# A change to a kernel

A Trainium2 kernel in Tile. Each change is traced through the code before it is run; then its result is given, and at the end why.

## The inputs

From the reference program:

~~~python
D_MODEL = 1024
BATCH = 1
SEQ = 512
DEPTH = 1
CTX_LEN = 256
GRID_W = 64
EPS = 1e-6
NEG_INF = -1e30
GDN_HEADS = 4
GDN_DK = 128
GDN_DV = 128
GDN_QKV = GDN_HEADS * (2 * GDN_DK + GDN_DV)
GDN_WIDTH = GDN_HEADS * GDN_DV
SHORT_CONV = 5
CHUNK = 64
ATT_HEADS = 8
ATT_KV_HEADS = 2
ATT_GROUP = ATT_HEADS // ATT_KV_HEADS
ATT_HD = 64
ATT_WIDTH = ATT_HEADS * ATT_HD
ATT_KV_WIDTH = ATT_KV_HEADS * ATT_HD
WINDOW = 128
ATT_BLOCK = 128
ROPE_BASE = 10000.0
AXIS_DIM = ATT_HD // 2
STATE_SIZES = (GDN_QKV, 2 * GDN_HEADS, 2 * GDN_HEADS, ATT_KV_WIDTH, ATT_KV_WIDTH)
REST_SIZES = (GDN_WIDTH, ATT_WIDTH, ATT_WIDTH, D_MODEL, D_MODEL)
N_STATE = GDN_QKV + 4 * GDN_HEADS + 2 * ATT_KV_WIDTH
N_IN = N_STATE + GDN_WIDTH + 2 * ATT_WIDTH + 2 * D_MODEL
DEPTH_2 = 2
PLE_DIM = 256
D_MIX = D_MODEL
MLA_HEADS = 8
MLA_NOPE = 64
MLA_ROPE = 32
MLA_V = 64
Q_LORA = 256
KV_LORA = 128
DIL_HEADS = 8
DIL_HEAD_DIM = 64
DIL_CONFIGS = ((128, 1), (512, 4), (2048, 16))
D_FF = 2816
NEG = -1e30
def setup_inputs(seed=0):
    out = dict(first_inputs(seed))
    for name, value in second_inputs(seed + 1).items():
        if name != "x":
            out[name + "_2"] = value
    return out
def setup_inputs(seed=0):
    import zlib
    import numpy as np
    out = dict(_drawn_inputs(seed))
    spreads = {}
    factors = {'ctx': 2.717,
     'norm_w': 8.0,
     'b_mod': 5.661,
     'a_log': 2.91,
     'gdn_norm_w': 26.702,
     'q_norm_w': 8.0,
     'k_norm_w': 8.0,
     'sink': 8.0,
     'q_norm_2': 58.76,
     'kv_norm_2': 29.912,
     'group_out_norm_2': 26.24,
     'norm_gains_2': 5.724}
    for name, (base, spread) in spreads.items():
        noise = np.random.default_rng([zlib.crc32(name.encode()), seed]).standard_normal(out[name].shape)
        drawn = base * np.exp(spread * noise) if base else spread * noise
        out[name] = jnp.asarray(drawn.astype(out[name].dtype))
    for name, factor in factors.items():
        out[name] = (out[name] * factor).astype(out[name].dtype)
    return out
~~~

## The kernel

This version passes the check below. Parts that the changes do not touch are left out, as marked.

~~~python
import math
from contextlib import ExitStack
import numpy as np
import concourse.bass as bass
import concourse.tile as tile
from concourse import mybir
F32 = mybir.dt.float32
F32R = mybir.dt.float32r
I32 = mybir.dt.int32
AF = mybir.ActivationFunctionType
ALU = mybir.AluOpType
AX = mybir.AxisListType
T = 512
D = 1024
EPS = 1e-6
HALVES = ((0, 256), (256, 512))
FF = 2816
NFF = FF // 128
PARTS = ((0, 8), (8, 15), (15, 22))
NEG = -1e30
class Kern:
    def __init__(self, tc, ctx, I, O):
# ... lines 23 to 31 stand in the diff
        nc = self.nc
        self.ident = self.const.tile([128, 128], F32, name="ident")
# ... lines 34 to 41 stand in the diff
        return self.psp.tile([128, 512], F32, name="ps" + kind, bufs={"n": 2, "g": 3, "x": 3}[kind])
    def wadd(self, p, n, r):
        self.wcyc = self.wcyc + [(p, n)] * n
        self.rcyc = self.rcyc + [(p, r)] * r
# ... lines 46 to 56 stand in the diff
        L = p.tile([128, 1024], F32R, name="wL", bufs=b)
        nc.scalar.activation(H[:, :n], raw[:, :n], AF.Copy)
        e = nc.vector if l == "v" else nc.gpsimd
        e.tensor_tensor(L[:, :n], raw[:, :n], H[:, :n].bitcast(F32), op=ALU.subtract)
        r = lambda t: t[:, :n].rearrange("p (k c) -> p k c", k=k)
        return r(H), r(L)
    def acc(self, ps, pairs, start=True, stop=True):
        m = len(pairs)
        for i, (l, r) in enumerate(pairs):
            self.nc.tensor.matmul(ps, lhsT=l, rhs=r, start=start and i == 0, stop=stop and i == m - 1)
    @staticmethod
    def fm(W, X, ks, kw0, c):
        out = []
        for k in ks:
            out += [(W[0][:, k - kw0, :], X[0][:, k, c[0]:c[1]]), (W[0][:, k - kw0, :], X[1][:, k, c[0]:c[1]]),
                    (W[1][:, k - kw0, :], X[0][:, k, c[0]:c[1]])]
        return out
    def split(self, H, L, src, h="a", l="v"):
        nc = self.nc
        if h == "a":
            nc.scalar.activation(H, src, AF.Copy)
        else:
            nc.vector.tensor_copy(H, src)
        e = nc.vector if l == "v" else nc.gpsimd
        e.tensor_tensor(L, src, H.bitcast(F32), op=ALU.subtract)
# ... lines 82 to 100 left out
        ps = self.ps("n")
# ... lines 102 to 107 left out
        ps = self.ps("n")
# ... lines 109 to 112 left out
    class SumSq:
        def __init__(self, K):
            self.K, self.a = K, None
        def add(self, src, scale=1.0):
            K, nc = self.K, self.K.nc
# ... lines 118 to 125 left out
        def rs(self, dim, nch, post=None, eps=EPS):
            K = self.K
            y, _ = K.rsq(K.sums([self.a], nch), nch, 1.0 / dim, eps, post)
            return K.bcast(y, nch)
    def scaled_split(self, H, L, src, gain, rsB, h="a", l="v"):
# ... lines 131 to 133 left out
        self.split(H, L, y, h, l)
    def prenorm(self, ss, c, gain):
        rsB = ss.rs(D, (c[1] - c[0]) // 128)
        for k in range(8):
            self.scaled_split(self.xnH[:, k, c[0]:c[1]], self.xnL[:, k, c[0]:c[1]], self.h[:, k, c[0]:c[1]],
                              gain[:, k:k + 1], rsB)
    def postnorm(self, ss, c, f, gain, post=None, out=None):
        nc = self.nc
        rsB = ss.rs(D, (c[1] - c[0]) // 128, post)
# ... lines 143 to 150 left out
            else:
                nc.vector.tensor_tensor(t, hk, t, op=ALU.add)
                nc.sync.dma_start(out[:, k, c[0]:c[1]], t)
        return s2
    def mods(self, p):
# ... lines 156 to 188 stand in the diff
        nc, I = self.nc, self.I
        xt = p.tile([128, 8, T], F32, name="xt")
        ct = p.tile([128, 8, 256], F32, name="ct")
        nc.sync.dma_start(xt, I["xT"])
        self.mods(p)
# ... lines 194 to 197 left out
        ps = self.ps("n")
        for i, (t, _, c) in enumerate(src):
# ... lines 200 to 205 left out
        rs, _ = self.rsq(ps[:, 0:12:2], 6, 1.0 / D, EPS)
        self.mod_cols(p, 1)
# ... lines 208 to 210 left out
        rx, rc = self.bcast(rs, 4), self.bcast(rs[:, 4:], 2)
        for t, col, r in ((xt, 0, rx), (ct, 1, rc)):
            for k in range(8):
                nc.vector.scalar_tensor_tensor(t[:, k], t[:, k], mg[:, k, col:col + 1], r, op0=ALU.mult, op1=ALU.mult)
        self.mod_cols(p, 0)
        for t, col, H, L in ((xt, 0, self.xnH, self.xnL), (ct, 1) + self.cx):
# ... lines 217 to 220 left out
    def state_tile(self, W, m=128, ctx=True):
        px = self.ps("g")
        self.acc(px[:m], self.fm(W, (self.xnH, self.xnL), range(8), 0, (0, T)))
        pc = None
        if ctx:
            pc = self.ps("n")
            self.acc(pc[:m, :256], self.fm(W, self.cx, range(8), 0, (0, 256)))
        return px, pc
    def gates(self, p):
        nc, I = self.nc, self.I
        px, pc = self.state_tile(self.w(I["wbd"], 8, 16), 16)
# ... lines 232 to 234 left out
        pt = self.ps("x")
# ... lines 236 to 241 left out
        th = t("bth")
        nc.scalar.activation(th, v[:, :, :8], AF.Tanh, scale=0.5)
        nc.vector.tensor_scalar(self.beta, th, 0.5, 0.5, op0=ALU.mult, op1=ALU.add)
# ... lines 245 to 274 left out
        pt = self.ps("x")
# ... lines 276 to 288 left out
    def conv_tile(self, p, px, pc, cw, dst):
# ... lines 290 to 298 left out
        th = p.tile([128, 772], F32, name="tA", bufs=3)[:, :n]
# ... lines 300 to 302 left out
        nc.scalar.activation(th, y, AF.Tanh, scale=0.5)
        nc.vector.scalar_tensor_tensor(dst, th, 1.0, y, op0=ALU.add, op1=ALU.mult)
# ... lines 305 to 307 left out
    def gdn_head(self, p, pe, h):
        nc, I = self.nc, self.I
# ... lines 310 to 324 left out
        px, pc = self.state_tile(self.w(I["wk"][h], 8, 128))
        self.conv_tile(pe, px, pc, cw[:, 1], kh)
        for ps, a, b in toks(kh):
            nc.scalar.activation(kT[:, a:b, :], ps[:, :128 * (b - a)].rearrange("p (c d) -> p c d", d=128), AF.Copy)
        sq = pe.tile([128, 772], F32, name="tA", bufs=3)[:, :768].rearrange("p (c d) -> p c d", d=128)
        nc.gpsimd.tensor_tensor(sq, kT, kT, op=ALU.mult)
        s6 = pe.tile([128, 6], F32, name="ks6")
        nc.vector.tensor_reduce(s6, sq, axis=AX.X, op=ALU.add)
        rs, nk = self.rsq(s6, 6, 0.25, EPS)
        rt = p.tile([128, 6], F32, name="rt", bufs=4)
        nc.vector.tensor_tensor(rt, rs, nk, op=ALU.mult)
        r2 = pe.tile([128, 6], F32, name="r2")
        nc.vector.scalar_tensor_tensor(r2, rs, 0.25, rs, op0=ALU.mult, op1=ALU.mult)
        bp = p.tile([128, 6, 2], F32, name="bp", bufs=4)
        nc.vector.tensor_tensor(bp, self.beta[:, :, h:h + 5:4], r2[:, :, None].to_broadcast([128, 6, 2]), op=ALU.mult)
        px, pc = self.state_tile(self.w(I["wv"][h], 8, 128))
        vh = pe.tile([128, 772], F32, name="tA", bufs=3)
        self.conv_tile(pe, px, pc, cw[:, 2], vh)
        for ps, a, b in toks(vh):
            for c in range(a, b):
                nc.scalar.activation(vT[:, c, :], ps[:, 128 * (c - a):128 * (c - a) + 128], AF.Copy, scale=rt[:, c:c + 1])
        px, _ = self.state_tile(self.w(I["wq"][h], 8, 128), ctx=False)
        self.conv_tile(pe, px, None, cw[:, 0], qh)
        sq = pe.tile([128, 772], F32, name="tA", bufs=3)[:, :T]
# ... lines 349 to 352 left out
    def gdn_systems(self, p, pc, pb, hp, hd):
        nc, I = self.nc, self.I
        C = pc.tile([128, 24, 128], F32, name="C", bufs=2)
        qk = p.tile([128, 2, 2, 4, 128], F32, name="qk", bufs=2)
        st = []
# ... lines 358 to 401 left out
        nc, I = self.nc, self.I
        A = p.tile([128, 1024], F32, name="big", bufs=3).rearrange("p (c d) -> p c d", d=32)
# ... lines 404 to 424 left out
    def gdn_inverse(self, p, C, dX):
# ... lines 426 to 430 left out
        for d in range(2):
            sl = slice(12 * d, 12 * d + 12)
# ... lines 433 to 438 left out
    def gdn_merge(self, p, C, Z, Y, d):
# ... lines 440 to 453 left out
        for i, (a, b) in enumerate(pairs):
# ... lines 455 to 458 left out
            if i == need:
# ... lines 460 to 462 left out
                nc.scalar.activation(Y[blk(b), 12 * d:12 * d + 12, blk(a % 2)], vy[blk(b)], AF.Copy, scale=-1.0)
        yield
        top, bot = (slice(0, 64), slice(64, 128)) if d == 0 else (slice(64, 128), slice(0, 64))
        for w in range(2):
# ... lines 467 to 471 left out
            nc.scalar.activation(Q2[bot], vq[bot], AF.Copy)
            yield
# ... lines 474 to 478 left out
            yield
    def gdn_steps(self, p, hd, st):
        nc = self.nc
        S = [None] * 8
        for step in range(6):
# ... lines 484 to 490 stand in the diff
                else:
                    c = step if d == 0 else 7 - step
                kc = H["kh"][:, self.chunk(c):self.chunk(c) + 128]
                g = 12 * d + 6 * hh + c
# ... lines 495 to 506 stand in the diff
                    nc.scalar.activation(vd, pb[:, :128], AF.Copy, scale=s["bpd"][:, c, :])
# ... lines 508 to 514 stand in the diff
                    eg = self.eg[:, c, s["r"]:s["r"] + 1]
                    if step < 4:
                        nc.scalar.activation(o, po[:, 128:256], AF.Copy)
                    else:
# ... lines 519 to 525 stand in the diff
                        nc.vector.tensor_copy(Sn, pn[:, :128])
# ... lines 527 to 532 stand in the diff
        for c in range(nch):
            nc.tensor.matmul(ps[:, 4 * c:4 * c + nh], lhsT=sq[:, 128 * c:128 * c + 128], rhs=self.hsel[:sq.shape[0], 0 if nh == 4 else 1, :nh],
                             start=True, stop=True)
        rs, _ = self.rsq(ps[:, :4 * nch].rearrange("p (c h) -> p c h", h=4)[:, :, :nh], nch * nh, 1.0 / 64, EPS)
        return rs
    def first(self, hctx):
        nc, I = self.nc, self.I
        with ExitStack() as fctx:
            self.fbp = self.pool(fctx, "fbp", 1)
            self.oacc = self.fbp.tile([128, 4, T], F32, name="oacc")
            self.eq = self.fbp.tile([128, 4, 4], F32, name="eq")
            self.rest = self.dram("rest", [24, 128, T])
# ... lines 545 to 557 stand in the diff
                        self.tables(p)
                        self.tri = self.fbp.tile([128, 2, 128], F32, name="tri")
                        nc.sync.dma_start(self.tri, I["k_tri"])
                        self.nmask = self.fbp.tile([128, 2, 128], F32, name="nmask")
                        nc.sync.dma_start(self.nmask, I["k_nmask"])
                        self.hsel = self.fbp.tile([128, 2, 4], F32, name="hsel")
# ... lines 564 to 566 left out
                    pe = self.pool(ectx, "early", 1, "right")
                    self.wadd(pe, 1, 1)
# ... lines 569 to 573 left out
                    with ExitStack() as gctx:
                        self.gates(self.pool(gctx, "gates", 1, "right"))
                    pw = self.pool(ectx, "winp", 1, "right")
                    ax = pw.tile([128, 2, T], F32, name="axt")
                    nc.sync.dma_start(ax, I["k_axial"])
                    hd = []
                    for h in range(4):
                        hd.append(self.gdn_head(gp, pe, h))
                        if h == 0:
                            self.win_kv(pw, pe, ax, KW, VW)
                        elif h < 3:
                            self.win_q(pw, ax, h - 1, QW)
                    self.wdrop(pe)
                self.late = self.pool(gdn, "late", 1)
                def rest():
                    for z in range(24):
                        W = self.w(I["wrest"][z], 8, 128, l="g")
                        ps, _ = self.state_tile(W, ctx=False)
                        t = self.late.tile([128, T], F32, name="stg", bufs=2)
                        nc.scalar.activation(t, ps, AF.Copy)
                        nc.sync.dma_start(self.rest[z], t)
                        yield
                with ExitStack() as sctx:
                    pc = self.pool(sctx, "gc", 1)
                    with ExitStack() as bctx:
                        pb = self.pool(bctx, "gbig", 1)
                        C, st, dC = zip(*[self.gdn_systems(self.late, pc, pb, hp, hd) for hp in range(2)])
                        dX = [self.gdn_blocks(pb, hp, dC[hp]) for hp in range(2)]
                    pi = self.pool(sctx, "ginv", 1)
                    Z, gens = zip(*[self.gdn_inverse(pi, C[hp], dX[hp]) for hp in range(2)])
                    for hp in range(2):
                        for s in st[hp]:
                            s["Z"] = Z[hp]
# ... lines 607 to 621 stand in the diff
        for nm in ("wkb", "wvb"):
            ps, pc = self.state_tile(self.w(I[nm], 8, 128))
            t = pe.tile([128, 772], F32, name="tA", bufs=3)[:, :768]
            nc.scalar.activation(t[:, :256], pc[:, :256], AF.Copy)
            nc.scalar.activation(t[:, 256:], ps, AF.Copy)
            raw.append(t)
        kraw, vraw = raw
        sq = pe.tile([128, 772], F32, name="tA", bufs=3)[:, :768]
        nc.scalar.activation(sq, kraw, AF.Square)
        rs = self.headnorm_rs(sq, 6, 2)
# ... lines 632 to 634 left out
        for z in range(2):
            nc.vector.tensor_copy(rx[:, :, 64 * z:64 * z + 64].rearrange("p c (h r) -> p c h r", h=2),
                                  rs.rearrange("p (c h) -> p c h", h=2)[:, :, :, None].to_broadcast([128, 6, 2, 32]))
        yk = p.tile([128, 768], F32, name="yk")
        for a, b in ((0, 4), (4, 6)):
            ps = self.ps("x")
            for c in range(a, b):
                nc.tensor.matmul(ps[:, 128 * (c - a):128 * (c - a) + 128], lhsT=rx[:, c], rhs=self.ident, start=True, stop=True)
            nc.vector.scalar_tensor_tensor(yk[:, 128 * a:128 * b], kraw[:, 128 * a:128 * b], kw, ps[:, :128 * (b - a)],
                                           op0=ALU.mult, op1=ALU.mult)
        def out(src, z, cols, n):
            H = p.tile([128, T], F32R, name="so_h", bufs=2)[:64, :n]
            L = p.tile([128, T], F32R, name="so_l", bufs=2)[:64, :n]
            self.split(H, L, src)
# ... lines 649 to 658 left out
        for c in range(6):
            ps = self.ps("x")
            nc.tensor.transpose(ps[:, :128], vraw[:, 128 * c:128 * c + 128], self.ident)
            self.v_out(p, ps[:, :128], VW[:, :, c, :], 2)
    def win_q(self, p, ax, g, QW):
        nc, I = self.nc, self.I
# ... lines 665 to 667 left out
        sq = []
        for z in range(2):
            ps, _ = self.state_tile(self.w(I["wqb"][2 * g + z], 8, 128), ctx=False)
# ... lines 671 to 673 left out
            sq.append(s)
        nc.gpsimd.tensor_tensor(sq[0], sq[0], sq[1], op=ALU.add)
        rs = self.headnorm_rs(sq[0], 4, 4).rearrange("p (c h) -> p c h", h=4)
        rx = p.tile([128, 6, 128], F32, name="rx")[:, :4]
        nc.vector.tensor_copy(rx.rearrange("p c (h r) -> p c h r", h=4), rs[:, :, :, None].to_broadcast([128, 4, 4, 32]))
        pb = self.ps("x")
        for c in range(4):
            nc.tensor.matmul(pb[:, 128 * c:128 * c + 128], lhsT=rx[:, c], rhs=self.ident, start=True, stop=True)
        for z in range(2):
            nc.vector.scalar_tensor_tensor(xs[:, z], xs[:, z], qw[:, z:z + 1], pb, op0=ALU.mult, op1=ALU.mult)
        o = self.rope_pair(p, xs[:, 0], xs[:, 1], ax[:, 0], ax[:, 1])
# ... lines 685 to 700 stand in the diff
            u = p.tile([128, T], F32, name="mu", bufs=2)
            nc.scalar.activation(u, t, AF.Tanh, scale=0.5)
# ... lines 703 to 777 stand in the diff
            self.split(yH[:, dm], yL[:, dm], t)
        ss = [self.SumSq(self) for _ in HALVES]
        ws = {}
        def tile_(dm, c):
            ps = self.ps("x" if dm % 2 else "g")
            n = c[1] - c[0]
            self.acc(ps[:, :n], self.fm(ws[dm], (yH, yL), range(8), 0, c))
            hk = self.h[:, dm, c[0]:c[1]]
            nc.vector.scalar_tensor_tensor(hk, ps[:, :n], gh[:, dm:dm + 1], hk, op0=ALU.mult, op1=ALU.add)
            for z, cc in enumerate(HALVES):
# ... lines 788 to 794 left out
        for z, c in enumerate(HALVES):
# ... lines 796 to 798 left out
        self.wdrop(p2)
    def win_scores(self, p, q, K, mk, sink, h):
        nc = self.nc
        sc = 64 ** -0.5
        den = p.tile([128, 4, 3], F32, name="wden", bufs=2)
        mn = p.tile([128, 4, 2], F32, name="wmn", bufs=2)
        rd = p.tile([128, 4], F32, name="wrd", bufs=2)
# ... lines 806 to 812 stand in the diff
            qi = q[:, 128 * i:128 * i + 128]
            self.acc(ps[:, :256], [(qi, K[:, z, :256]) for z in range(2)])
            self.acc(ps[:, 256:], [(qi, K[:, z, 256 + 128 * lo:512 + 128 * lo]) for z in range(2)])
            nc.vector.tensor_tensor_reduce(out=S[:, :512], in0=ps, in1=mk[:, 1 if i == 0 else 0], scale=-sc,
                                           scalar=sink[:, 1, h:h + 1], op0=ALU.add, op1=ALU.min, accum_out=mn[:, i, 0:1])
            m = mn[:, i, 0:1]
            n = 512
            if i in (1, 2):
                n = 640
                ps = self.ps("g")
                self.acc(ps[:, :128], [(qi, K[:, z, 384 + 128 * i:512 + 128 * i]) for z in range(2)])
                nc.vector.tensor_tensor_reduce(out=S[:, 512:], in0=ps[:, :128], in1=mk[:, 1, 384:], scale=-sc, scalar=m,
                                               op0=ALU.add, op1=ALU.min, accum_out=mn[:, i, 1:2])
                m = mn[:, i, 1:2]
            nc.scalar.activation(S[:, :n], S[:, :n], AF.Exp, bias=m, scale=-1.0, accum_out=den[:, i, 0:1])
            nc.scalar.activation(den[:, i, 1:2], sink[:, 0, h:h + 1], AF.Exp, bias=m)
            nc.vector.tensor_tensor(den[:, i, 2:3], den[:, i, 0:1], den[:, i, 1:2], op=ALU.add)
            nc.vector.reciprocal(rd[:, i:i + 1], den[:, i, 2:3])
            nc.gpsimd.tensor_tensor(S[:, :n], S[:, :n], rd[:, i:i + 1].to_broadcast([128, n]), op=ALU.mult)
        return Ss
    def win_values(self, p, Ss, V, o, odd):
        nc = self.nc
        seg = {0: (0, 0, 0, 4), 1: (1, 0, 0, 4), 2: (2, 0, 0, 2), 5: (2, 256, 2, 2), 3: (3, 0, 0, 3), 4: (4, 0, 1, 3)}
        used = (512, 512, 512, 384, 384)
# ... lines 837 to 853 stand in the diff
                nc.tensor.matmul(pv[:, 128 * i0:128 * (i0 + ni)], lhsT=V[:, j, :], rhs=pts[b][y][:, c0:c0 + 128 * ni],
                                 start=x == 0 and y == 0, stop=x == 5 and y == 1)
        lo, hi = slice(0, 64), slice(64, 128)
        mine, other = (hi, lo) if odd else (lo, hi)
        t = p.tile([128, T], F32, name="wpvt", bufs=1)
        nc.scalar.activation(t[mine], pv[other], AF.Copy)
        nc.vector.tensor_tensor(o[mine], pv[mine], t[mine], op=ALU.add)
    def ffn(self, l, j, g_out, g_next):
        nc, I = self.nc, self.I
        X = (self.xnH, self.xnL)
        with ExitStack() as ctx:
            p = self.pool(ctx, "ffn", 1)
            wx = self.pool(ctx, "wx", 1)
            self.wadd(wx, 4, 0)
# ... lines 868 to 870 left out
            def gu(W, ff, c):
                if ff not in A:
                    A[ff] = tuple(p.tile([128, T], F32R, name="a" + z, bufs=9) for z in "HL")
                pg, pu = self.ps("g"), self.ps("x")
                n = c[1] - c[0]
                self.acc(pg[:, :n], self.fm(W[0], X, range(8), 0, c))
                self.acc(pu[:, :n], self.fm(W[1], X, range(8), 0, c))
# ... lines 878 to 881 left out
                self.split(A[ff][0][:, c[0]:c[1]], A[ff][1][:, c[0]:c[1]], a, h="v")
            def gw(ff):
                return [self.w(I["gu"][l, j, ff, z], 8, 128) for z in range(2)]
            ss = [self.SumSq(self) for _ in HALVES]
# ... lines 886 to 939 left out
    def split_out(self, p, src, dsts, n=128, h="a", l="v"):
        H = p.tile([128, T], F32R, name="so_h", bufs=2)[:n]
        L = p.tile([128, T], F32R, name="so_l", bufs=2)[:n]
# ... lines 943 to 948 left out
    def head_scores(self, p, passes, mask, sc):
# ... lines 950 to 953 left out
        Ss = []
        for i in range(4):
# ... lines 956 to 958 left out
            S = p.tile([128, T], F32, name="S", bufs=8)[:, :n]
# ... lines 960 to 966 left out
    def head_values(self, p, Ss, V, o, odd):
        nc = self.nc
        seg = {0: (0, 0), 1: (1, 0), 3: (1, 384), 2: (2, 0)}
        PH, PL = [], []
        for b, (js, n) in enumerate((((0,), 512), ((1, 3), 512), ((2,), 256))):
            pt = self.ps("x")
            for j in js:
                for i in range(j, 4):
                    c0 = seg[j][1] + 128 * (i - j)
                    nc.tensor.transpose(pt[:, c0:c0 + 128], Ss[i][:, 128 * j:128 * j + 128], self.ident)
            H = p.tile([128, T], F32R, name="ptH", bufs=3)[:, :n]
            L = p.tile([128, T], F32R, name="ptL", bufs=3)[:, :n]
# ... lines 979 to 981 left out
        pv = self.ps("x")
# ... lines 983 to 994 left out
    def v_out(self, p, ps, dst, nh=8):
# ... lines 996 to 1001 left out
    def mixer(self, l, G):
        nc, I = self.nc, self.I
        X = (self.xnH, self.xnL)
# ... lines 1005 to 1007 left out
        with ExitStack() as ctx:
            p = self.pool(ctx, "mix", 1)
            mk = p.tile([128, 2, T], F32, name="mk")
# ... lines 1011 to 1022 left out
            def dil():
                for g in range(2):
                    hs = slice(4 * g, 4 * g + 4)
                    for z in range(2):
                        x = []
                        for y in range(2):
                            W = self.w(I["win"][l, 3 + 4 * g + 2 * z + y], 8, 128)
# ... lines 1030 to 1043 left out
                    W = [self.w(I["wvd"][l, g, z], 4, 256) for z in range(2)]
# ... lines 1045 to 1055 left out
            fill = dil()
            self.fk = "x"
            with ExitStack() as c2:
                p2 = self.pool(c2, "mix2", 1)
# ... lines 1060 to 1067 left out
                for c in HALVES:
                    n = c[1] - c[0]
                    sq, sk = self.SumSq(self), self.SumSq(self)
# ... lines 1071 to 1095 left out
                W = self.w(I["wqr"][l], 4, 128)
# ... lines 1097 to 1129 left out
            pa = self.pool(ctx, "att", 1)
            def scores(n):
                h = n % 8
                Kd, Qd, Vd = (KM, QM, VM) if n < 8 else (KD, QD, VD)
                q = pa.tile([128, 2, T], F32R, name="qh", bufs=2)
                k = pa.tile([128, 2, T], F32R, name="kh", bufs=2)
                v = pa.tile([128, 4, 128], F32R, name="vh", bufs=2)
                r = 96 if n < 8 else 128
                if n < 8:
                    nc.sync.dma_start(q[:r].bitcast(F32), Qd[h])
                else:
                    nc.sync.dma_start(q[:r, 0, :].bitcast(F32), Qd[h])
                nc.sync.dma_start(k[:r].bitcast(F32), Kd[h])
                nc.sync.dma_start(v.bitcast(F32), Vd[h])
                q, k = q[:r], k[:r]
                if n < 8:
                    ps = [(q[:, 0], k[:, 0]), (q[:, 0], k[:, 1]), (q[:, 1], k[:, 0])]
                else:
                    ps = [(q[:, 0], k[:, 0]), (q[:, 0], k[:, 1])]
                return self.head_scores(pa, ps, mk[:, n // 8], 96 ** -0.5 if n < 8 else 64 ** -0.5), v
            self.fk = "n"
            cur = scores(0)
            f = None
            ss = [self.SumSq(self) for _ in HALVES]
            for n in range(16):
# ... lines 1155 to 1160 left out
                nxt = scores(n + 1) if n < 15 else None
# ... lines 1162 to 1164 left out
                cur = nxt
# ... lines 1166 to 1190 left out
    def ple(self, l, G, g_next):
        nc, I = self.nc, self.I
        X = (self.xnH, self.xnL)
# ... lines 1194 to 1207 left out
                t = p.tile([128, T], F32, name="pt", bufs=2)[:, :n]
# ... lines 1209 to 1230 left out
    def tables(self, p):
        nc, I = self.nc, self.I
        self.trig = self.dram("trig", [112, T])
        t = lambda nm, dt=F32: p.tile([112, T], dt, name=nm)
        pi, pf, u, kf = t("pi", I32), t("pf"), t("tu"), t("tk")
# ... lines 1236 to 1243 left out
        c1, c2 = 6.28125, 0.0019340515136718750
# ... lines 1245 to 1254 left out
    def ple_products(self, p, l, tag):
        nc, I = self.nc, self.I
        x = p.tile([128, 2, T], F32, name="px")
        nc.sync.dma_start(x, I["pT"][l])
        H = p.tile([128, 2, T], F32R, name="pxH")
        L = p.tile([128, 2, T], F32R, name="pxL")
        self.split(H, L, x)
        for z in range(2):
            W = self.w(I["wple"][l, z], 8, 128)
            for y in range(4):
                ps = self.ps(tag)
                self.acc(ps, self.fm([w_[:, 2 * y:2 * y + 2] for w_ in W], (H, L), range(2), 0, (0, T)))
                t = p.tile([128, T], F32, name="plt", bufs=2)
                nc.vector.tensor_copy(t, ps)
                nc.sync.dma_start(self.ple_dram[l, 4 * z + y], t)
            yield
    def second(self):
        nc, I = self.nc, self.I
# ... lines 1273 to 1279 left out
    def run(self, ctx, parts="fs"):
        nc, I = self.nc, self.I
# ... lines 1282 to 1284 left out
        hctx = ctx.enter_context(ExitStack())
        with ExitStack() as c1:
            self.np_, self.nb = self.pool(c1, "np1", 1), 2
            if "f" in parts:
                self.first(hctx)
        self.np_, self.nb = self.pool(ctx, "np2", 1), 3
        wp2 = self.pool(ctx, "wp2", 1)
        self.wadd(wp2, 2, 1)
        if "f" not in parts:
            with ExitStack() as c1:
                p = self.pool(c1, "alone", 1)
# ... lines 1296 to 1312 stand in the diff
    r, c = a.shape
    return a.reshape(r // n, n, c).transpose(1, 0, 2)
def _wt(w, cols=None, per=128):
    if cols is not None:
        w = w[:, cols]
    K, N = w.shape
    return w.reshape(K // 128, 128, N // per, per).transpose(2, 1, 0, 3).reshape(N // per, 128, K // 128 * per)
def _vec(v):
    return v.reshape(-1, 128).T
def _half_cols(base, heads, hd):
    h = hd // 2
    a = [base + hd * x + i for x in heads for i in range(h)]
    return a, [i + h for i in a]
def prep_second(inp):
    f = lambda k: np.asarray(inp[k])
    A = {}
    A["gains"] = f("norm_gains_2").reshape(2, 8, 8, 128).transpose(3, 0, 1, 2)
    win = f("w_in_2")
    out, kr, vd = [], [], []
    b = 416
    for l in range(2):
        tiles = [_wt(win[l], np.arange(384))]
        for g in range(2):
            for z in range(2):
                c1, c2 = _half_cols(b + 512 * z, range(4 * g, 4 * g + 4), 64)
                tiles += [_wt(win[l], c1), _wt(win[l], c2)]
        out.append(np.concatenate(tiles))
# ... lines 1340 to 1381 left out
def prep_first(inp):
    f = lambda k: np.asarray(inp[k])
    A = {}
# ... lines 1385 to 1387 left out
    A["wmod"] = f("w_mod")[0].reshape(8, 128, 3 * D)
# ... lines 1389 to 1407 left out
    qn, kn = f("q_norm_w")[0], f("k_norm_w")[0]
    A["qnw"] = np.stack([np.tile(qn[q1], 4), np.tile(qn[q2], 4)], -1)
    A["knw"] = np.concatenate([np.tile(kn[q1], 2), np.tile(kn[q2], 2)]).reshape(128, 1)
    A["sink"] = np.broadcast_to(f("sink")[0].reshape(1, 8), (128, 8))
    wa, wb = _wt(f("w_proj_a")[0]), _wt(f("w_proj_b")[0])
# ... lines 1413 to 1419 stand in the diff
    hs = np.zeros((128, 2, 4), np.float32)
    hs[ar(128), 0, ar(128) // 32] = 1
    hs[ar(128), 1, ar(128) // 32 % 2] = 1
    A["k_hsel"] = hs
    inv = np.float32(10000.0) ** (-ar(0, 32, 2, dtype=np.float32) / np.float32(32))
    t = ar(T)
    ang = np.concatenate([(t // 64).astype(np.float32)[None] * inv[:, None], (t % 64).astype(np.float32)[None] * inv[:, None]])
    ang = np.tile(ang, (4, 1)).astype(np.float64)
    A["k_axial"] = np.stack([np.cos(ang), np.sin(ang)], 1).astype(np.float32)
    p, u = ar(128)[:, None], ar(128)[None, :]
    z = np.zeros((128, 128))
    prev, nxt = np.where(u >= p, 0.0, NEG), np.where(u <= p, 0.0, NEG)
    A["k_wmask"] = np.stack([np.concatenate([z, z, prev, z], 1), np.concatenate([z, z, z, nxt], 1)], 1).astype(np.float32)
    return A
def _half_axial(base, heads):
    a = [base + 64 * x + i for x in heads for i in list(range(16)) + list(range(32, 48))]
    return a, [i + 16 for i in a]
_SHAPE = (1, T, D)
def kernel(**inputs):
# ... lines 1439 to 1442 left out
    arrays = {"in_" + k: np.ascontiguousarray(v) for k, v in arrays.items()}
    I = {k[3:]: nc.dram_tensor(k, a.shape, mybir.dt.from_np(a.dtype), kind="ExternalInput").ap() for k, a in arrays.items()}
# ... lines 1445 to 1451 left out
~~~

## The check

Each version is built for the chip and then run in the instruction-level simulator with its race detector on. The run must end, and the outputs must be finite and agree with the reference within bounds. A version can fail by a data race, a semaphore race, a deadlock, NaN or inf, wrong values, a read of memory that it has not written, or a refusal by the build. The simulator fills memory that was never written with NaN and refuses most reads of bytes that still belong to an earlier tile. Tile gives a tile its slot at its first write; tiles of one tag take their slots in the order in which the code first writes them, while other ready work may be reordered; a deadlock over slots is found when the kernel is built.

## Change 1, to the kernel above

~~~diff
--- before.py
+++ after.py
@@ -23,9 +23,8 @@
         self.tc, self.nc, self.I, self.O = tc, tc.nc, I, O
         self.n = 0
         self.const = self.pool(ctx, "const", 1)
-        self.xnp = self.pool(ctx, "xnp", 1)
         self.wp = self.pool(ctx, "wp", 1)
-        self.wcyc, self.rcyc, self.wn = [], [], 0
+        self.wcyc, self.rcyc, self.wn, self.rn = [], [], 0, 0
         self.wadd(self.wp, 2, 2)
         self.psp = ctx.enter_context(tc.tile_pool(name="psp", bufs=1, space=bass.MemoryType.PSUM))
         self.drp = ctx.enter_context(tc.tile_pool(name="drp", bufs=1, space=bass.MemoryType.DRAM))
@@ -34,8 +33,9 @@
         nc.sync.dma_start(self.ident, I["k_ident"])
         self.ones2 = self.const.tile([128, 2], F32, name="ones2")
         nc.vector.memset(self.ones2, 1.0)
-        self.xnH = self.xnp.tile([128, 8, T], F32R, name="xnH")
-        self.xnL = self.xnp.tile([128, 8, T], F32R, name="xnL")
+    def xn(self, p):
+        self.xnH = p.tile([128, 8, T], F32R, name="xnH")
+        self.xnL = p.tile([128, 8, T], F32R, name="xnL")
     def pool(self, ctx, name, bufs, side="left"):
         return ctx.enter_context(self.tc.tile_pool(name=name, bufs=bufs, side=side, reuse_waits="tile"))
     def ps(self, kind="g"):
@@ -46,11 +46,15 @@
     def wdrop(self, p):
         self.wcyc = [x for x in self.wcyc if x[0] is not p]
         self.rcyc = [x for x in self.rcyc if x[0] is not p]
+    def raw(self, ap, n):
+        p, b = self.rcyc[self.rn % len(self.rcyc)]
+        self.rn += 1
+        raw = p.tile([128, 1024], F32, name="wraw", bufs=b)
+        self.nc.sync.dma_start(raw[:, :n], ap)
+        return raw
     def w(self, ap, k, c, l="v"):
         nc, n = self.nc, k * c
-        p, b = self.rcyc[self.wn % len(self.rcyc)]
-        raw = p.tile([128, 1024], F32, name="wraw", bufs=b)
-        nc.sync.dma_start(raw[:, :n], ap)
+        raw = self.raw(ap, n)
         p, b = self.wcyc[self.wn % len(self.wcyc)]
         self.wn += 1
         H = p.tile([128, 1024], F32R, name="wH", bufs=b)
@@ -156,33 +160,27 @@
         nc, I = self.nc, self.I
         cc = p.tile([128, 8, 2], F32, name="cc")
         nc.sync.dma_start(cc, I["cc"])
-        self.sel4 = self.fbp.tile([4, 2], F32, name="sel4")
-        nc.sync.dma_start(self.sel4, I["k_sel4"])
         self.bmod = self.fbp.tile([128, 24], F32, name="bmod")
         nc.sync.dma_start(self.bmod, I["bmod"])
         th = p.tile([128, 8, 2], F32, name="cth")
         nc.scalar.activation(th, cc, AF.Tanh, scale=0.5)
         nc.vector.scalar_tensor_tensor(th, th, 1.0, cc, op0=ALU.add, op1=ALU.mult)
-        sl = p.tile([128, 8, 2], F32, name="csl")
-        nc.vector.tensor_scalar(sl, th, 0.5, None, op0=ALU.mult)
-        self.c4 = self.fbp.tile([128, 8, 4], F32R, name="c4")
-        self.split(self.c4[:, :, 0:2], self.c4[:, :, 2:4], sl)
+        self.c2 = self.fbp.tile([128, 8, 2], F32, name="c2")
+        nc.vector.tensor_scalar(self.c2, th, 0.5, None, op0=ALU.mult)
         self.mod = self.fbp.tile([128, 24, 2], F32, name="mod")
     def mod_cols(self, p, z, tag="x"):
         nc, I = self.nc, self.I
         ps = [self.ps(tag) for _ in range(2)]
         for k in range(8):
-            W = self.w(I["wmod"][k][:, 1024 * z:1024 * z + 1024], 1, 1024)
+            W = self.raw(I["wmod"][k][:, 1024 * z:1024 * z + 1024], 1024)
             for y in range(2):
-                for i in range(2):
-                    nc.tensor.matmul(ps[y][:4], lhsT=self.c4[:, k, :], rhs=W[i][:, 0, 512 * y:512 * y + 512],
-                                     start=k == 0 and i == 0, stop=k == 7 and i == 1)
-        rows = p.tile([4, 1024], F32, name="mrows", bufs=1)
+                nc.tensor.matmul(ps[y][:2], lhsT=self.c2[:, k, :], rhs=W[:, 512 * y:512 * y + 512], start=k == 0, stop=k == 7)
+        rows = p.tile([2, 1024], F32, name="mrows", bufs=1)
         for y in range(2):
-            nc.scalar.activation(rows[:, 512 * y:512 * y + 512], ps[y][:4], AF.Copy)
+            nc.scalar.activation(rows[:, 512 * y:512 * y + 512], ps[y][:2], AF.Copy)
         pc = self.ps("n")
         for t in range(8):
-            nc.tensor.matmul(pc[:, 2 * t:2 * t + 2], lhsT=rows[:, 128 * t:128 * t + 128], rhs=self.sel4, start=True, stop=True)
+            nc.tensor.matmul(pc[:, 2 * t:2 * t + 2], lhsT=rows[:, 128 * t:128 * t + 128], rhs=self.ident[:2, :2], start=True, stop=True)
         nc.vector.tensor_tensor(self.mod[:, 8 * z:8 * z + 8, :], pc[:, :16].rearrange("p (t c) -> p t c", c=2),
                                 self.bmod[:, 8 * z:8 * z + 8, None].to_broadcast([128, 8, 2]), op=ALU.add)
     def inputs(self, p):
@@ -484,7 +482,6 @@
             for z, s in enumerate(st):
                 qk, Z = s["qk"], s["Z"]
                 h, d, hh = s["h"], s["d"], s["hh"]
-                tag = "n" if z in (2, 5, 7) else "x"
                 H = hd[h]
                 if step < 2:
                     c = step if d == 0 else 1 - step
@@ -495,12 +492,12 @@
                 if S[z] is None:
                     r = H["vT"][:, c, :]
                 else:
-                    pa = self.ps(tag)
+                    pa = self.ps("x")
                     nc.tensor.matmul(pa[:, :128], lhsT=kc, rhs=S[z], start=True, stop=True)
                     r = p.tile([128, 128], F32, name="gr_", bufs=5)
                     nc.vector.scalar_tensor_tensor(r, pa[:, :128], self.negeg[:, c, s["r"]:s["r"] + 1], H["vT"][:, c, :],
                                                    op0=ALU.mult, op1=ALU.add)
-                pb = self.ps(tag)
+                pb = self.ps("x")
                 nc.tensor.matmul(pb[:, :128], lhsT=Z[:, g, :], rhs=r, start=True, stop=True)
                 if step < 5:
                     vd = p.tile([128, 128], F32, name="vd", bufs=5)
@@ -508,7 +505,7 @@
                 if c >= 2:
                     u = p.tile([128, 128], F32, name="u", bufs=5)
                     nc.vector.tensor_scalar(u, pb[:, :128], H["bp"][:, c, d:d + 1], None, op0=ALU.mult)
-                    po = self.ps(tag)
+                    po = self.ps("x")
                     nc.tensor.matmul(po[:, :128], lhsT=H["qh"][:, 128 * (c - 2):128 * (c - 1)], rhs=S[z], start=True, stop=True)
                     nc.tensor.matmul(po[:, 128:256], lhsT=qk[:, d, hh, c - 2, :], rhs=u, start=True, stop=True)
                     o = self.oacc[:, h, 128 * (c - 2):128 * (c - 1)]
@@ -519,7 +516,7 @@
                         nc.vector.tensor_tensor(o, o, po[:, 128:256], op=ALU.add)
                     nc.vector.scalar_tensor_tensor(o, po[:, :128], eg, o, op0=ALU.mult, op1=ALU.add)
                 if step < 5:
-                    pn = self.ps(tag)
+                    pn = self.ps("x")
                     nc.tensor.matmul(pn[:, :128], lhsT=H["kT"][:, c, :], rhs=vd, start=True, stop=True)
                     Sn = p.tile([128, 128], F32, name="S%d" % z, bufs=2)
                     if S[z] is None:
@@ -527,6 +524,7 @@
                     else:
                         nc.vector.scalar_tensor_tensor(Sn, S[z], s["egl"][:, c, :], pn[:, :128], op0=ALU.mult, op1=ALU.add)
                     S[z] = Sn
+            yield
     def headnorm_rs(self, sq, nch, nh):
         nc = self.nc
         ps = self.ps("x")
@@ -545,13 +543,15 @@
             QW = self.dram("QW", [8, 128, T])
             KW = self.dram("KW", [2, 128, 2, 768])
             VW = self.dram("VW", [2, 128, 6, 128])
+            xctx = fctx.enter_context(ExitStack())
+            self.xn(self.pool(xctx, "xn1", 1, "right"))
             with ExitStack() as gdn:
                 with ExitStack() as ectx:
                     pe = self.pool(ectx, "ctxn", 1, "right")
                     self.cx = tuple(pe.tile([128, 8, 256], F32R, name="c" + z) for z in "HL")
                     with ExitStack() as sctx:
                         p = self.pool(sctx, "start", 1)
-                        self.wadd(p, 2, 4)
+                        self.wadd(p, 1, 4)
                         for _ in self.ple_products(p, 0, "g"):
                             pass
                         self.inputs(p)
@@ -607,15 +607,17 @@
                         for _ in range(6):
                             for g in gens[hp]:
                                 next(g, None)
+                for _ in rest():
+                    pass
+                xctx.close()
+                wctx = fctx.enter_context(ExitStack())
+                pa = self.pool(wctx, "wina", 1, "right")
+                heads = self.win_heads(pa, QW, KW, VW)
                 with ExitStack() as sctx:
-                    self.gdn_steps(self.pool(sctx, "gst", 1), hd, st[0] + st[1])
-                    for _ in rest():
-                        pass
-            hp = self.pool(hctx, "hp", 1, "right")
-            self.h = hp.tile([128, 8, T], F32, name="h")
-            nc.sync.dma_start(self.h, I["xT"])
+                    for _ in self.gdn_steps(self.pool(sctx, "gst", 1), hd, st[0] + st[1]):
+                        next(heads)
             with ExitStack() as actx:
-                self.window(actx, QW, KW, VW)
+                self.merge_(actx, wctx, hctx, heads)
     def win_kv(self, p, pe, ax, KW, VW):
         nc, I = self.nc, self.I
         raw = []
@@ -685,16 +687,42 @@
         hs = slice(4 * g, 4 * g + 4)
         for z in range(2):
             self.split_out(p, o[z], [(QW[hs, 32 * z:32 * z + 32, :], QW[hs, 64 + 32 * z:96 + 32 * z, :])])
-    def window(self, ctx, QW, KW, VW):
-        nc, I = self.nc, self.I
-        p = self.pool(ctx, "win", 1)
-        ob = p.tile([128, 4, T], F32, name="ob")
+    def win_heads(self, p, QW, KW, VW):
+        nc, I = self.nc, self.I
+        mk = p.tile([128, 2, T], F32, name="wmk")
+        nc.sync.dma_start(mk, I["k_wmask"])
+        sink = p.tile([128, 2, 8], F32, name="sink")
+        nc.sync.dma_start(sink[:, 0], I["sink"])
+        nc.vector.tensor_scalar(sink[:, 1], sink[:, 0], -1.0, None, op0=ALU.mult)
+        kv = {}
+        def scores(h):
+            if h % 4 == 0:
+                K = p.tile([128, 2, 768], F32R, name="wK", bufs=1)
+                nc.sync.dma_start(K.bitcast(F32), KW[h // 4])
+                V = p.tile([128, 6, 128], F32R, name="wV", bufs=2)
+                nc.sync.dma_start(V.bitcast(F32), VW[h // 4])
+                kv["K"], kv[h // 4] = K, V
+            q = p.tile([128, T], F32R, name="wQ", bufs=2)
+            nc.sync.dma_start(q.bitcast(F32), QW[h])
+            return self.win_scores(p, q, kv["K"], mk, sink, h)
+        self.ob = {}
+        cur = scores(0)
+        for h in range(8):
+            if h % 2 == 0:
+                self.ob[h // 2] = p.tile([128, T], F32, name="ob%d" % (h // 2))
+            nxt = scores(h + 1) if h < 7 else None
+            self.win_values(p, cur, kv[h // 4], self.ob[h // 2], h % 2)
+            cur = nxt
+            yield
+    def merge_(self, ctx, wctx, hctx, heads):
+        nc, I = self.nc, self.I
+        p = self.pool(ctx, "merge", 1)
         ra = p.tile([128, 8, T], F32, name="ra")
+        yb = [p.tile([128, 4, T], F32R, name="yb" + z) for z in "HL"]
         gw = p.tile([128, 1], F32, name="gw")
         nc.sync.dma_start(gw, I["gdnw"])
         nc.vector.tensor_scalar(gw, gw, 0.5, None, op0=ALU.mult)
         gh = p.tile([128, 8], F32, name="gh")
-        X = (self.xnH, self.xnL)
         def silu2(z):
             t = p.tile([128, T], F32, name="mz", bufs=2)
             nc.sync.dma_start(t, self.rest[z])
@@ -703,75 +731,66 @@
             nc.vector.scalar_tensor_tensor(u, u, 1.0, t, op0=ALU.add, op1=ALU.mult)
             return u
         def gated(dm, z, ps, dst):
-            t = p.tile([128, T], F32, name="mg_", bufs=3)
+            t = p.tile([128, T], F32, name="mg_", bufs=2)
             nc.sync.dma_start(t, self.rest[8 + 8 * z + dm])
             nc.scalar.activation(t, t, AF.Tanh, scale=0.5)
             nc.vector.scalar_tensor_tensor(dst, t, 1.0, ps, op0=ALU.add, op1=ALU.mult)
-        def fill():
+        def fill(pf, ya):
             for dm in range(8):
                 W = self.w(I["wab"][dm][:, :512], 4, 128)
-                ps = self.ps("n")
-                self.acc(ps, self.fm(W, X, range(4), 0, (0, T)))
+                ps = self.ps("x")
+                self.acc(ps, self.fm(W, ya, range(4), 0, (0, T)))
                 gated(dm, 0, ps, ra[:, dm])
                 yield
-            self.mod_cols(p, 2, "n")
+            for _ in self.ple_products(pf, 1, "x"):
+                yield
+            self.mod_cols(pf, 2)
             nc.vector.tensor_scalar(gh, self.mod[:, 16:24, 0], 0.5, None, op0=ALU.mult)
             yield
-        with ExitStack() as wctx:
-            pw = self.pool(wctx, "wina", 1)
-            mk = pw.tile([128, 2, T], F32, name="wmk")
-            nc.sync.dma_start(mk, I["k_wmask"])
-            sink = pw.tile([128, 2, 8], F32, name="sink")
-            nc.sync.dma_start(sink[:, 0], I["sink"])
-            nc.vector.tensor_scalar(sink[:, 1], sink[:, 0], -1.0, None, op0=ALU.mult)
-            rs = []
+        with ExitStack() as yctx:
+            pf = self.pool(yctx, "mfill", 1)
+            ya = [pf.tile([128, 4, T], F32R, name="ya" + z) for z in "HL"]
             for h in range(4):
                 o = self.oacc[:, h].rearrange("p (c d) -> p c d", d=128)
-                sq = pw.tile([128, 4, 128], F32, name="osq", bufs=2)
+                sq = pf.tile([128, 4, 128], F32, name="osq", bufs=2)
                 nc.gpsimd.tensor_tensor(sq, o, o, op=ALU.mult)
-                v = pw.tile([128, 4], F32, name="ov", bufs=4)
+                v = pf.tile([128, 4], F32, name="ov", bufs=4)
                 nc.vector.tensor_reduce(v, sq, axis=AX.X, op=ALU.add)
                 nc.vector.scalar_tensor_tensor(v, v, 1.0 / 128, self.eq[:, h, :], op0=ALU.mult, op1=ALU.add)
                 rs, _ = self.rsq(v, 4, 1.0, 0.0)
                 nc.gpsimd.tensor_tensor(sq, o, rs[:, :, None].to_broadcast([128, 4, 128]), op=ALU.mult)
-                ps = self.ps("n")
+                ps = self.ps("x")
                 for c in range(4):
                     nc.tensor.transpose(ps[:, 128 * c:128 * c + 128], sq[:, c], self.ident)
                 u = silu2(h)
                 nc.vector.scalar_tensor_tensor(u, ps, gw, u, op0=ALU.mult, op1=ALU.mult)
-                self.split(self.xnH[:, h], self.xnL[:, h], u)
-            fg = fill()
-            kv = {}
-            def scores(h):
-                if h % 4 == 0:
-                    K = pw.tile([128, 2, 768], F32R, name="wK", bufs=1)
-                    nc.sync.dma_start(K.bitcast(F32), KW[h // 4])
-                    V = pw.tile([128, 6, 128], F32R, name="wV", bufs=2)
-                    nc.sync.dma_start(V.bitcast(F32), VW[h // 4])
-                    kv["K"], kv[h // 4] = K, V
-                q = pw.tile([128, T], F32R, name="wQ", bufs=2)
-                nc.sync.dma_start(q.bitcast(F32), QW[h])
-                return self.win_scores(pw, q, kv["K"], mk, sink, h)
-            cur = scores(0)
-            for h in range(8):
-                next(fg, None)
-                nxt = scores(h + 1) if h < 7 else None
-                self.win_values(pw, cur, kv[h // 4], ob[:, h // 2], h % 2)
-                cur = nxt
-                if h % 2:
-                    u = silu2(4 + h // 2)
-                    nc.vector.scalar_tensor_tensor(u, ob[:, h // 2], 0.5, u, op0=ALU.mult, op1=ALU.mult)
-                    self.split(self.xnH[:, 4 + h // 2], self.xnL[:, 4 + h // 2], u)
+                self.split(ya[0][:, h], ya[1][:, h], u)
+            fg = fill(pf, ya)
+            def half(h):
+                u = silu2(4 + h)
+                nc.vector.scalar_tensor_tensor(u, self.ob[h], 0.5, u, op0=ALU.mult, op1=ALU.mult)
+                self.split(yb[0][:, h], yb[1][:, h], u)
+            for h in range(3):
+                half(h)
+            for _ in heads:
+                for _ in range(4):
+                    next(fg, None)
+            half(3)
             for _ in fg:
                 pass
-        p2 = self.pool(ctx, "merge", 1)
+        wctx.close()
+        hp = self.pool(hctx, "hp", 1, "right")
+        self.h = hp.tile([128, 8, T], F32, name="h")
+        nc.sync.dma_start(self.h, I["xT"])
+        self.xn(hp)
+        p2 = self.pool(ctx, "merge2", 1)
         self.wadd(p2, 3, 1)
         yH = p2.tile([128, 8, T], F32R, name="yH")
         yL = p2.tile([128, 8, T], F32R, name="yL")
         for dm in range(8):
             W = self.w(I["wab"][dm][:, 512:], 4, 128)
             ps = self.ps("x" if dm % 2 else "g")
-            self.acc(ps, self.fm(W, X, range(4, 8), 4, (0, T)))
+            self.acc(ps, self.fm(W, yb, range(4), 0, (0, T)))
             t = p2.tile([128, T], F32, name="mt", bufs=2)
             gated(dm, 1, ps, t)
             nc.gpsimd.tensor_tensor(t, t, ra[:, dm], op=ALU.add)
@@ -806,7 +825,7 @@
         nc.gpsimd.memset(den, 0.0)
         Ss = []
         for i in range(4):
-            S = p.tile([128, 640], F32, name="wS", bufs=8)
+            S = p.tile([128, 640], F32, name="wS", bufs=6)
             Ss.append(S)
             lo = max(i - 1, 0)
             ps = self.ps("g")
@@ -837,17 +856,17 @@
         col = lambda i, j: 128 * j if j < 2 else 128 * (j - max(i - 1, 0))
         pts = []
         for b in range(5):
-            pt = self.ps("x")
+            pt = self.ps("n")
             for j, (bb, c0, i0, ni) in seg.items():
                 if bb == b:
                     for i in range(i0, i0 + ni):
                         nc.tensor.transpose(pt[:, c0 + 128 * (i - i0):c0 + 128 * (i - i0) + 128],
                                             Ss[i][:, col(i, j):col(i, j) + 128], self.ident)
-            H = p.tile([128, T], F32R, name="wPH", bufs=5)[:, :used[b]]
-            L = p.tile([128, T], F32R, name="wPL", bufs=5)[:, :used[b]]
+            H = p.tile([128, T], F32R, name="wPH", bufs=3)[:, :used[b]]
+            L = p.tile([128, T], F32R, name="wPL", bufs=3)[:, :used[b]]
             self.split(H, L, pt[:, :used[b]])
             pts.append((H, L))
-        pv = self.ps("x")
+        pv = self.ps("n")
         for x, j in enumerate((0, 1, 2, 5, 3, 4)):
             b, c0, i0, ni = seg[j]
             for y in range(2):
@@ -1296,17 +1315,17 @@
                 self.tables(p)
                 for _ in self.ple_products(p, 0, "g"):
                     pass
+                for _ in self.ple_products(p, 1, "g"):
+                    pass
             hp = self.pool(hctx, "hp", 1, "right")
             self.h = hp.tile([128, 8, T], F32, name="h")
             nc.sync.dma_start(self.h, I["xt"])
+            self.xn(hp)
             for c in HALVES:
                 ss = self.SumSq(self)
                 for k in range(8):
                     ss.add(self.h[:, k, c[0]:c[1]])
                 self.prenorm(ss, c, self.gains[:, 0, 0])
-        with ExitStack() as c1:
-            for _ in self.ple_products(self.pool(c1, "plep", 1), 1, "g"):
-                pass
         if "s" in parts:
             self.second()
 def _ft(a, n=128):
@@ -1413,7 +1432,6 @@
     A["wab"] = np.concatenate([wa, wb], -1)
     A["wo1"] = _wt(f("w_out")[0])
     ar = np.arange
-    A["k_sel4"] = np.tile(np.eye(2, dtype=np.float32), (2, 1))
     j, i = ar(128)[:, None], ar(128)[None, :]
     A["k_tri"] = np.stack([j <= i, j >= i], 1).astype(np.float32)
     A["k_nmask"] = np.stack([np.where(j <= i, 0.0, NEG), np.where(j >= i, 0.0, NEG)], 1).astype(np.float32)
~~~

### Trace

1. The diff in order.
 - `__init__`: the pool `xnp` goes, `rn` is added, and `xn(p)` creates `xnH`/`xnL`.
 - `raw()` takes the DMA half of `w()`, tag `wraw`.
 - `mods`/`mod_cols`: F32 `c2` with raw F32 weights, PSUM rows `[:2]`, `rows [2,1024]`, and `ident[:2, :2]` for `sel4`.
 - `gdn_steps`: every PSUM tile takes tag `x`, and there is a `yield` per step.
 - `first`: `xn1` on the right, `wadd(p, 1, 4)`, `rest()` moved before the steps, then `xctx.close()`, pool `wina`, and heads interleaved with the steps.
 - `window` splits into `win_heads` (tiles `ob0` to `ob3`) and `merge_` (`ya`, `yb`, `mg_` bufs 3 to 2, `fill` on tag `x`, and `hp` with a fresh `xn`).
 - `win_scores`: `wS` bufs 8 to 6.
 - `win_values`: `pt` and `pv` move from tag `x` to tag `n`; `wPH`/`wPL` bufs 5 to 3.
 - `run`: `ple_products(p, 1, "g")` moves and `self.xn(hp)` is added. Host: `k_sel4` is gone.

2. Who writes `xnH` under each new owner? In `first`, `self.xn(self.pool(xctx, "xn1", 1, "right"))` runs before `self.inputs(p)`, which fills both. The last printed readers before the close are the `state_tile` calls of `rest()`, drained by `for _ in rest(): pass`. The steps read `hd`, `Z`, `qk` and `oacc`. `merge_` reads `ya` and `yb`. The later `self.xn(hp)` makes new tiles, written by `prenorm` before the second part. This closes.

3. Is the `mod_cols` product legal and the same? `lhsT=self.c2[:, k, :]` is [128,2], `W[:, 512*y:512*y+512]` is [128,512], and the output `ps[y][:2]` is 2 KiB per partition, one bank. Both operands are F32. `start=k == 0`, `stop=k == 7` gives one group of eight per bank. Then `rows[:, 128*t:...]` is [2,128] against `ident[:2, :2]`, giving [128,2], which is the transpose; the old `sel4` summed the high and low rows to the same thing. `raw` writes all 1024 columns before the read. Values hold.

4. Does the generator count fit? `gdn_steps` yields six times, so `next(heads)` runs six times. The first call runs the prologue, `scores(0)`, `scores(1)` and `win_values` of head 0. The sixth ends with head 5 done, so `ob[0]`, `ob[1]` and `ob[2]` are full: even heads write partitions 0 to 63, odd heads 64 to 127. `half(0..2)` read just those. `for _ in heads` does heads 6 and 7, then `half(3)` reads `ob[3]`. Order and contents hold. The right-side pools close in nested order: `ectx` before `xctx`, and `wctx` before `hp`.

5. Can `wS` with 6 slots hold two heads of scores? Head 0 takes 4 tiles. Head 1 takes 2 more, and its third needs `Ss[0]` of head 0 back. That tile's last readers are the transposes of `win_values` for head 0, which write `pt` on tag `n`. They do not need head 1's scores, and head 1's scores use tag `g`. Other ready work may be reordered, so this pair alone does not lock. Those transposes must themselves be able to proceed, which leads to the next step.

6. Does the three-slot ring in `win_values` suffice? The loop makes five pairs:
 `pt = self.ps("n")`, transposes, `H = p.tile(... name="wPH", bufs=3)`, `L` likewise, `self.split(H, L, pt[:, :used[b]])`, `pts.append((H, L))`.
 Only after the loop come `pv = self.ps("n")` and the matmuls with `rhs=pts[b][y][...]`.
 Run for head 0, with tag `n` having two slots (`{"n": 2, "g": 3, "x": 3}`):
 - b=0: `pt0` takes n slot 0; the split writes H0/L0 into wPH/wPL slot 0; `pt0` is released.
 - b=1: `pt1` takes n slot 1; H1/L1 take slot 1; `pt1` is released.
 - b=2: `pt2` takes n slot 0; H2/L2 take slot 2; `pt2` is released.
 - b=3: `pt3` takes n slot 1. The split must write H3, but the three wPH slots hold H0, H1 and H2. H0 is freed after its last reader.
 H0's last reader is a matmul of x=0 (j=0, `seg[0]` gives b=0), and its output is `pv`.

7. Could those matmuls issue early and free H0? They need only H0, L0, V and a slot for `pv`. Had `pv` a slot, H0 would be freed and the ring would turn over: x=0 frees H0/L0 and x=1 frees H1/L1, enough for H3 and H4. The order 0, 1, 2, 5, 3, 4 over `seg` visits b = 0, 1, 2, 2, 3, 4, which suits that. So the smaller ring alone is not fatal; the question is whether `pv` can have a slot.

8. When does `pv` get its slot? It is a tile of tag `n`, first written in code order after `pt3` and `pt4`. `pt4` can take n slot 0, free since `pt2` was read. Now `pt3` and `pt4` hold both n slots.
 - `pv` needs `pt3` or `pt4` released.
 - `pt3` is released by the split into H3/L3, and `pt4` by the split into H4/L4.
 - H3 needs H0's slot; H4 comes after H3 in tag `wPH`.
 - H0's slot needs the x=0 matmul, `start=x == 0 and y == 0`, whose output is `pv`.
 The chain is `pv` -> release of `pt3` -> H3 -> release of H0 -> matmul x=0 -> `pv`. It is a closed cycle. No reordering opens it, since it consists of data edges, slot releases and the within-tag order of first writes. Letting `pv` go before `pt4` would open it, but the tag order forbids that.

9. Check of the baseline counts: with 5 wPH slots all five splits could complete, every `pt` was released, and `pv` then found a slot. With tag `x` at 3 slots and 3 wPH slots, `pt3`, `pt4` and `pv` would have fitted at once. The change takes both margins together.

10. The rest, briefly. `mg_` at 2 bufs: each tile dies inside `gated`. In `gdn_steps`, `pa`, `pb`, `po` and `pn` on `x` with three slots are read before later allocations need them; `po` depends on `u` from `pb`, which is already written. `fill` uses `x`: `ps[0]` and `ps[1]` in `mod_cols` take two of three, and `pc` takes `n`, so it fits. The SBUF total cannot be formed, because many pool contents are in left-out lines.

11. Weighing: the printed lines show a slot cycle at the very first `win_values` call, certain on every schedule and found when the kernel is built. A space refusal could come before it but nothing printed shows one. No race or value fault was found beside it. The forecast is that the build reports a deadlock over slots between tags `n` and `wPH`/`wPL`.

Verdict before the run: it deadlocks (chance of passing: 3 in 100).

### Result

The version deadlocked.

~~~text
DeadlockException: Deadlock detected!
Tile wK_4766 (needed by I-4767, InstDMACopy from kernel.py::701) is waiting for a slot of tag 'wK' (without tag= or offset=, a tile's tag is its name) of pool 'wina' (bufs=1); all of that tag's slots are held by wK_3935.
Tile wPH_4095 (needed by I-4097, InstActivation from kernel.py::81) is waiting for a slot of tag 'wPH' (without tag= or offset=, a tile's tag is its name) of pool 'wina' (bufs=3); all of that tag's slots are held by wPH_4069, wPH_4078, wPH_4087.
Tile psn_4107 (needed by I-4108, InstMatmult from kernel.py::873) is waiting for a slot of tag 'psn' (without tag= or offset=, a tile's tag is its name) of pool 'psp' (bufs=2); all of that tag's slots are held by psn_4091, psn_4099.
Tile wden_4772 (needed by I-4775, InstMemset from kernel.py::825) is waiting for a slot of tag 'wden' (without tag= or offset=, a tile's tag is its name) of pool 'wina' (bufs=2); all of that tag's slots are held by wden_4221, wden_4495.
Tile wS_4253 (needed by I-4259, InstCustomDveAnt from kernel.py::835) is waiting for a slot of tag 'wS' (without tag= or offset=, a tile's tag is its name) of pool 'wina' (bufs=6); all of that tag's slots are held by wS_4008, wS_4020, wS_4036, wS_4052, wS_4225, wS_4237.
Tile psg_4500 (needed by I-4501, InstMatmult from kernel.py::70) is waiting for a slot of tag 'psg' (without tag= or offset=, a tile's tag is its name) of pool 'psp' (bufs=3); all of that tag's slots are held by psg_4254, psg_4260, psg_4270.
Tile wQ_5044 (needed by I-5045, InstDMACopy from kernel.py::706) is waiting for a slot of tag 'wQ' (without tag= or offset=, a tile's tag is its name) of pool 'wina' (bufs=2); all of that tag's slots are held by wQ_4493, wQ_4770.
Tile mu_5598 (needed by I-5599, InstActivation from kernel.py::730) is waiting for a slot of tag 'mu' (without tag= or offset=, a tile's tag is its name) of pool 'merge' (bufs=2); all of that tag's slots are held by mu_5582, mu_5590.
[cut]
~~~

## Trying a fix

Steps 6 to 8 found it: psn_4107 is pv, psn_4091 and psn_4099 are pt3 and pt4, and wPH_4095 is H3, waiting on wPH_4069, wPH_4078 and wPH_4087. Issuing each block's matmuls inside the loop keeps three slots; the cut list's other printed waits follow.

~~~diff
--- before.py
+++ after.py
@@ -855,5 +855,5 @@
         used = (512, 512, 512, 384, 384)
         col = lambda i, j: 128 * j if j < 2 else 128 * (j - max(i - 1, 0))
-        pts = []
+        pv = self.ps("n")
         for b in range(5):
             pt = self.ps("n")
@@ -866,11 +866,10 @@
             L = p.tile([128, T], F32R, name="wPL", bufs=3)[:, :used[b]]
             self.split(H, L, pt[:, :used[b]])
-            pts.append((H, L))
-        pv = self.ps("n")
-        for x, j in enumerate((0, 1, 2, 5, 3, 4)):
-            b, c0, i0, ni = seg[j]
-            for y in range(2):
-                nc.tensor.matmul(pv[:, 128 * i0:128 * (i0 + ni)], lhsT=V[:, j, :], rhs=pts[b][y][:, c0:c0 + 128 * ni],
-                                 start=x == 0 and y == 0, stop=x == 5 and y == 1)
+            for x, j in enumerate((0, 1, 2, 5, 3, 4)):
+                bb, c0, i0, ni = seg[j]
+                if bb == b:
+                    for y in range(2):
+                        nc.tensor.matmul(pv[:, 128 * i0:128 * (i0 + ni)], lhsT=V[:, j, :], rhs=(H, L)[y][:, c0:c0 + 128 * ni],
+                                         start=x == 0 and y == 0, stop=x == 5 and y == 1)
         lo, hi = slice(0, 64), slice(64, 128)
         mine, other = (hi, lo) if odd else (lo, hi)
~~~

First writes on tag n become pt0, pv, pt1 to pt4. While pv holds one slot, each pt uses the other and leaves after its split; H0 and L0 are free before H3 and L3. The accumulation order and flags stay the same, and no SBUF is added. The remaining risk is a value, space or later slot fault that the deadlock hid, since the pools of merge_ rest partly on left-out lines. Chance of passing: 76 in 100.

The patched version passed the check.

The run confirms that the patch cures the fault for the check, and that no later fault was hidden behind it there; the patched version was not run on a chip. It keeps the three `wPH`/`wPL` slots and tag `n`. It gives up an overlap: while `pv` fills, successive `pt` tiles share the one other slot. Five `wPH`/`wPL` slots would also break the cycle, at 8 KiB more SBUF per partition and part of the change.

## Why change 1 failed

The deciding rule is that tiles of one tag take slots in order of first write and hold them until their last use, read or write. The order comes from the check's text, and the holding from how the message lists the holders. Before the change, five `wPH`/`wPL` slots let every split complete, so every `pt` could go before `pv`.

On a chip. The build stops while the instructions are being ordered, so no program exists and nothing reaches a chip.

The trace in hindsight. Step 8 decided it, prepared by steps 6 and 7. Its remark that letting `pv` go before `pt4` would open the cycle is borne out: the patched version writes `pv` first before the second `pt`. Step 5 is right that head 1's scores do not lock: by the tile numbers, the six `wS` held are head 1's four (`wS_4008` to `wS_4052`, numbered just before the first `wPH`) and head 2's first two, and the one waiting is head 2's third. Step 9 says that 3 `wPH` slots with tag `x` at 3 would fit `pt3`, `pt4` and `pv`; that variant was not run. Step 10's open SBUF total and step 2's claim that `inputs` fills both `xnH` and `xnL` rested on left-out lines. The patched version settles those doubts for the check, since it leaves both places alone and passes.

To carry over. When a change shrinks a ring whose tiles are all kept until after a loop, or moves the final accumulator into the loop's own PSUM tag, count both tags together at the first trip past the ring's size: the accumulator must get a slot while the last loop tiles still hold theirs.
